# A change to a kernel

A Trainium2 kernel in Tile. Each change is traced through the code before it is run; then its result is given, and at the end why.

## The inputs

From the reference program:

~~~python
D_MODEL = 2048
BATCH = 1
SEQ = 256
DEPTH = 1
HEAD_DIM = 128
MOBA_HEADS = 8
MOBA_BLOCK = 256
MOBA_TOPK = 3
MOBA_Q_CHUNK = 32
SB_HEADS = 8
SB_Q_BLOCK = 128
POOL_WINDOWS = (2, 4, 8, 16)
POOL_GROUPS = len(POOL_WINDOWS)
POOL_GROUP = 256
POOL_WIDTH = POOL_GROUP * POOL_GROUPS
MOBA_WIDTH = MOBA_HEADS * HEAD_DIM
SB_WIDTH = SB_HEADS * HEAD_DIM
N_BRANCH = 3
IN_WIDTH = 3 * MOBA_WIDTH + POOL_WIDTH + 3 * SB_WIDTH + N_BRANCH * D_MODEL
D_FF = -(-8 * D_MODEL // (3 * 256)) * 256
REL_BUCKETS = 32
REL_MAX_EXACT = 16
REL_MAX_DIST = 2048
EPS = 1e-6
NEG = -1e30
kernel_name = "hybrid_moba_pool_stickbreak_block"
_drawn_inputs = setup_inputs
def setup_inputs(seed: int = 0) -> dict:
    key = jax.random.key(seed)
    ks = jax.random.split(key, 16)
    nrm = lambda k, shape, fan: jax.random.normal(k, shape, jnp.float32) * (fan ** -0.5)
    return {
        "x": jax.random.normal(ks[0], (BATCH, SEQ, D_MODEL), jnp.float32),
        "norm_mix": 1.0 + 0.02 * jax.random.normal(ks[1], (DEPTH, D_MODEL), jnp.float32),
        "norm_ffn": 1.0 + 0.02 * jax.random.normal(ks[2], (DEPTH, D_MODEL), jnp.float32),
        "w_in": nrm(ks[3], (DEPTH, D_MODEL, IN_WIDTH), D_MODEL),
        "w_pool": nrm(ks[4], (DEPTH, POOL_GROUPS, POOL_GROUP, POOL_GROUP), POOL_GROUP),
        "pool_scale": 1.0 + 0.02 * jax.random.normal(ks[5], (DEPTH, POOL_WIDTH), jnp.float32),
        "w_br_a": nrm(ks[6], (DEPTH, MOBA_WIDTH, D_MODEL), MOBA_WIDTH),
        "w_br_b": nrm(ks[7], (DEPTH, POOL_WIDTH, D_MODEL), POOL_WIDTH),
        "w_br_c": nrm(ks[8], (DEPTH, SB_WIDTH, D_MODEL), SB_WIDTH),
        "w_out": nrm(ks[9], (DEPTH, D_MODEL, D_MODEL), D_MODEL),
        "w_gate": nrm(ks[10], (DEPTH, D_MODEL, D_FF), D_MODEL),
        "w_up": nrm(ks[11], (DEPTH, D_MODEL, D_FF), D_MODEL),
        "w_down": nrm(ks[12], (DEPTH, D_FF, D_MODEL), D_FF),
        "rel_bias": 0.5 * jax.random.normal(ks[13], (MOBA_HEADS, REL_BUCKETS), jnp.float32),
        "norm_final": 1.0 + 0.02 * jax.random.normal(ks[14], (D_MODEL,), jnp.float32),
    }
def setup_inputs(seed=0):
    import zlib
    import numpy as np
    out = dict(_drawn_inputs(seed))
    spreads = {}
    factors = {'norm_mix': 4.138, 'norm_ffn': 12.543, 'pool_scale': 6.064, 'norm_final': 7.749}
    for name, (base, spread) in spreads.items():
        noise = np.random.default_rng([zlib.crc32(name.encode()), seed]).standard_normal(out[name].shape)
        drawn = base * np.exp(spread * noise) if base else spread * noise
        out[name] = __import__('jax').numpy.asarray(drawn.astype(out[name].dtype))
    for name, factor in factors.items():
        out[name] = (out[name] * factor).astype(out[name].dtype)
    return out
~~~

## The kernel

This version passes the check below. Lines that stand in the diff are not repeated here, as marked.

~~~python
from contextlib import ExitStack
import numpy as np
import concourse.bass as bass
import concourse.tile as tile
from concourse import mybir
from concourse._compat import with_exitstack
from concourse.masks import make_identity
F32 = mybir.dt.float32
F32R = mybir.dt.float32r
AF = mybir.ActivationFunctionType
OP = mybir.AluOpType
AX = mybir.AxisListType
P = 128
D_MODEL = 2048
SEQ = 256
HEAD_DIM = 128
HEADS = 8
WIDTH = HEADS * HEAD_DIM
POOL_WINDOWS = (2, 4, 8, 16)
POOL_GROUP = 256
D_FF = 5632
REL_BUCKETS = 32
REL_MAX_EXACT = 16
REL_MAX_DIST = 2048
EPS = 1e-6
NEG = -1e30
NT = SEQ // P
KT = D_MODEL // P
CH = 512
PARTS = ((0, 6), (6, 11))
def bucket_spans():
    n = np.arange(SEQ)
    nf = np.maximum(n, 1).astype(np.float32)
    large = REL_MAX_EXACT + (
        np.log(nf / REL_MAX_EXACT) / np.float32(np.log(REL_MAX_DIST / REL_MAX_EXACT))
        * (REL_BUCKETS - REL_MAX_EXACT)
    ).astype(np.int32)
    b = np.where(n < REL_MAX_EXACT, n, np.minimum(large, REL_BUCKETS - 1))
    return [(int(v), int(n[b == v].min()), int(n[b == v].max())) for v in np.unique(b)]
@with_exitstack
def trunk(ctx: ExitStack, tc: tile.TileContext, x, norm_mix, norm_ffn, w_in, w_pool, pool_scale,
          w_br_a, w_br_b, w_br_c, w_out, w_gate, w_up, w_down, rel_bias, norm_final, out):
    nc = tc.nc
    x, out = x[0], out[0]
    w_in, w_pool, w_out = w_in[0], w_pool[0], w_out[0]
    w_br = (w_br_a[0], w_br_b[0], w_br_c[0])
# ... lines 47 to 56 stand in the diff
        return f"{s}_{uid[0]}"
# ... lines 58 to 68 stand in the diff
            nc.vector.tensor_tensor(lo, src, f32(hi), OP.subtract)
# ... lines 70 to 79 stand in the diff
    nc.scalar.dma_start(nrows[32:40], pool_scale[0].rearrange("(k p) -> k p", p=P))
    rel = const.tile([HEADS, REL_BUCKETS], F32, name="rel")
    nc.scalar.dma_start(rel, rel_bias)
# ... lines 83 to 187 stand in the diff
            nc.gpsimd.tensor_copy(ext[:, SEQ - 1 - hi:SEQ - lo],
                                  rel[:, b:b + 1].to_broadcast([HEADS, hi - lo + 1]))
        ext_d = dram.tile([HEADS, 384], F32, name="ext_d")
        nc.gpsimd.dma_start(ext_d, ext)
        flipped = slot([HEADS, SEQ])
        nc.gpsimd.dma_start(flipped, bass.AP(tensor=ext_d.tensor, offset=ext_d.offset,
                                             ap=[[1, P], [384, HEADS], [1, SEQ]]))
        swap = const.tile([P, P], F32, name="swap")
# ... lines 196 to 292 stand in the diff
            for many, n in ((first, P + 16), (then, P)):
                b = bands[:, at:at + n]
                at += n
                nc.gpsimd.memset(b, 1.0 / w)
                if many is first:
                    for s in range(w - 1):
                        nc.gpsimd.memset(b[:, s:s + 1], 1.0 / (s + 1))
                nc.gpsimd.affine_select(out=b, in_=b, pattern=[[1, n]], base=0, channel_multiplier=-1,
                                        compare_op=OP.is_ge, fill=0.0)
                nc.gpsimd.affine_select(out=b, in_=b, pattern=[[-1, n]], base=w - 1, channel_multiplier=1,
# ... lines 303 to 318 stand in the diff
                nc.tensor.matmul(ps[:, i, :P + 16], u[:, 0, s], first[c2], start=True, stop=False,
                                 skip_group_check=True)
# ... lines 321 to 330 stand in the diff
                                     start=k == 0, stop=k == 1)
# ... lines 332 to 420 stand in the diff
def kernel(**inputs):
    import concourse.bacc as bacc
    from concourse.bass_utils import run_bass_kernel_spmd
    nc = bacc.Bacc("TRN2", target_bir_lowering=False, num_devices=1)
    arrays, args = {}, []
    for n in _INS:
        a = np.ascontiguousarray(inputs[n])
        arrays[f"in_{n}_dram"] = a
        args.append(nc.dram_tensor(f"in_{n}_dram", a.shape, mybir.dt.from_np(a.dtype), kind="ExternalInput").ap())
    for i, (shape, dtype) in enumerate(_OUTS):
        dt = mybir.dt.from_np(np.dtype(dtype))
        args.append(nc.dram_tensor(f"out_{i}_dram", shape, dt, kind="ExternalOutput").ap())
    with tile.TileContext(nc) as tc:
        trunk(tc, *args)
    r = run_bass_kernel_spmd(nc, [arrays], core_ids=[0])
    return r.results[0]["out_0_dram"]
~~~

## The check

Each version is built for the chip and then run in the instruction-level simulator with its race detector on. The run must end, and the outputs must be finite and agree with the reference within bounds. A version can fail by a data race, a semaphore race, a deadlock, NaN or inf, wrong values, a read of memory that it has not written, or a refusal by the build. The simulator fills memory that was never written with NaN and refuses most reads of bytes that still belong to an earlier tile. Tile gives a tile its slot at its first write; tiles of one tag take their slots in the order in which the code first writes them, while other ready work may be reordered; a deadlock over slots is found when the kernel is built.

## Change 1, to the kernel above

~~~diff
--- before.py
+++ after.py
@@ -47,10 +47,11 @@
     w_gate, w_up, w_down = w_gate[0], w_up[0], w_down[0]
     const = ctx.enter_context(tc.tile_pool(name="const", bufs=1))
     slots = ctx.enter_context(tc.tile_pool(name="slots", bufs=14))
-    wpool = ctx.enter_context(tc.tile_pool(name="wpool", bufs=3))
+    wpool = ctx.enter_context(tc.tile_pool(name="wpool", bufs=4))
     work = ctx.enter_context(tc.tile_pool(name="work", bufs=2))
     psum = ctx.enter_context(tc.tile_pool(name="psum", bufs=4, space=bass.MemoryType.PSUM))
     dram = ctx.enter_context(tc.tile_pool(name="dram", bufs=1, space=bass.MemoryType.DRAM))
+    ctx.enter_context(tc.manual_schedule())
     uid = [0]
     def name(s):
         uid[0] += 1
@@ -58,11 +59,19 @@
     def slot(shape, dt=F32):
         return slots.tile([P] + shape, dt, tag="slot", name=name("slot"))
     def wk():
-        return work.tile([P, CH], F32, tag="wk", name=name("wk"), bufs=5)
+        return work.tile([P, CH], F32, tag="wk", name=name("wk"), bufs=7)
+    def t3():
+        return work.tile([P, 768], F32, tag="t3", name=name("t3"), bufs=4)
     def bank(tag, bufs):
         return psum.tile([P, CH], F32, tag=tag, name=name(tag), bufs=bufs)
+    def tp():
+        return bank("tp", 2)
     def f32(ap):
         return ap.bitcast(F32)
+    def cols(n):
+        return slice(n * CH, (n + 1) * CH)
+    def toks(t):
+        return slice(t * P, (t + 1) * P)
     def split(hi, lo, src, scale=None):
         if scale is None:
             nc.scalar.activation(hi, src, AF.Copy)
@@ -70,10 +79,19 @@
         else:
             nc.scalar.activation(hi, src, AF.Copy, scale=scale)
             nc.vector.scalar_tensor_tensor(lo, src, scale, f32(hi), OP.mult, OP.subtract)
+    def branch():
+        return slot([HEADS, SEQ], F32R), slot([HEADS, SEQ], F32R)
+    class Halves:
+        def __init__(self, n=KT):
+            self.hi = [slot([8, SEQ], F32R) for _ in range(n // 8)]
+            self.lo = [slot([8, SEQ], F32R) for _ in range(n // 8)]
+        def __call__(self, kt):
+            return self.hi[kt // 8][:, kt % 8, :], self.lo[kt // 8][:, kt % 8, :]
     xt = [slot([D_MODEL]) for _ in range(NT)]
-    for c in range(4):
+    def load_x(c):
         for t in range(NT):
-            nc.sync.dma_start(xt[t][:, c * CH:(c + 1) * CH], x[t * P:(t + 1) * P, c * CH:(c + 1) * CH])
+            nc.sync.dma_start(xt[t][:, cols(c)], x[toks(t), cols(c)])
+    load_x(0)
     nrows = const.tile([40, P], F32, name="nrows")
     nc.scalar.dma_start(nrows[0:16], norm_mix[0].rearrange("(k p) -> k p", p=P))
     nc.scalar.dma_start(nrows[16:32], norm_ffn[0].rearrange("(k p) -> k p", p=P))
@@ -83,105 +101,173 @@
     ident = const.tile([P, P], F32, name="ident")
     make_identity(nc, ident)
     ncols = const.tile([P, 40], F32, name="ncols")
-    pt = bank("tp", 2)
+    pt = tp()
     nc.tensor.transpose(pt[:, :40], nrows, ident[:40, :40])
     nc.vector.tensor_copy(ncols, pt[:, :40])
-    eps_t = const.tile([P, 1], F32, name="eps_t")
-    nc.vector.memset(eps_t, EPS)
-    def rstd_of(ss, n, tag):
-        a = const.tile([P, 6], F32, name=name(tag))
-        if n > 1:
-            nc.vector.tensor_reduce(a[:, 0:1], ss, AX.X, OP.add)
-            ss = a[:, 0:1]
-        nc.vector.tensor_scalar(a[:, 1:2], ss, 1.0 / D_MODEL, EPS, OP.mult, OP.add)
-        nc.scalar.activation(a[:, 2:3], a[:, 1:2], AF.Sqrt)
-        nc.vector.reciprocal(a[:, 3:4], a[:, 2:3])
-        r = a[:, 3:4]
-        nc.vector.scalar_tensor_tensor(a[:, 4:5], r, r, a[:, 1:2], OP.mult, OP.mult)
-        nc.vector.tensor_scalar(a[:, 4:5], a[:, 4:5], -0.5, 1.5, OP.mult, OP.add)
-        nc.vector.tensor_mul(a[:, 5:6], r, a[:, 4:5])
-        return a[:, 5:6]
-    def transposed(dst_hi, dst_lo, srcs, scale=None):
-        pt = bank("tp", 2)
+    def rstd_of(a):
+        nc.vector.tensor_reduce(a[:, 4:5], a[:, 0:4], AX.X, OP.add)
+        nc.vector.tensor_scalar(a[:, 5:6], a[:, 4:5], 1.0 / D_MODEL, EPS, OP.mult, OP.add)
+        nc.scalar.activation(a[:, 6:7], a[:, 5:6], AF.Sqrt)
+        r = a[:, 7:8]
+        nc.vector.reciprocal(r, a[:, 6:7])
+        nc.vector.scalar_tensor_tensor(a[:, 8:9], r, r, a[:, 5:6], OP.mult, OP.mult)
+        nc.vector.tensor_scalar(a[:, 8:9], a[:, 8:9], -0.5, 1.5, OP.mult, OP.add)
+        nc.vector.tensor_mul(a[:, 9:10], r, a[:, 8:9])
+    def stat(tag):
+        return [const.tile([P, 10], F32, name=name(tag)) for _ in range(NT)]
+    def square_sum(dst, src):
+        nc.scalar.activation(wk(), src, AF.Square, accum_out=dst)
+    def transposed(dst, srcs, scale=None):
+        pt = tp()
         for t in range(NT):
-            nc.tensor.transpose(pt[:, t * P:(t + 1) * P], srcs[t], ident)
-        split(dst_hi, dst_lo, pt[:, :SEQ], scale)
-    class Halves:
-        def __init__(self, n=KT):
-            self.hi = [slot([8, SEQ], F32R) for _ in range(n // 8)]
-            self.lo = [slot([8, SEQ], F32R) for _ in range(n // 8)]
-        def at(self, kt):
-            return self.hi[kt // 8][:, kt % 8, :], self.lo[kt // 8][:, kt % 8, :]
+            nc.tensor.transpose(pt[:, toks(t)], srcs[t], ident)
+        split(*dst, pt[:, :SEQ], scale)
+    st1, st2, st3 = stat("st1"), stat("st2"), stat("st3")
+    rstd1 = [st1[t][:, 9:10] for t in range(NT)]
+    rstd2 = [st2[t][:, 9:10] for t in range(NT)]
+    rstd3 = [st3[t][:, 9:10] for t in range(NT)]
+    qscale = [const.tile([P, 1], F32, name=name("qs")) for _ in range(NT)]
     xT = Halves()
-    for kt in range(KT):
-        hi, lo = xT.at(kt)
-        transposed(hi, lo, [xt[t][:, kt * P:(kt + 1) * P] for t in range(NT)], ncols[:, kt:kt + 1])
-    rstd1, qscale = [], []
-    for t in range(NT):
-        ss = const.tile([P, 1], F32, name=name("ss"))
-        junk = slot([D_MODEL])
-        nc.scalar.activation(junk, xt[t], AF.Square, accum_out=ss)
-        rstd1.append(rstd_of(ss, 1, "rstd1"))
-        qs = const.tile([P, 1], F32, name=name("qs"))
-        nc.vector.tensor_scalar(qs, rstd1[t], HEAD_DIM ** -0.5, None, OP.mult)
-        qscale.append(qs)
-    def project(lhs, kts, w, row0, col0):
-        acc = [bank("acc", 4) for _ in range(NT)]
-        n = len(kts)
-        quads = [(i, min(4, n - i)) for i in range(0, n, 4)]
-        for i, m in quads:
-            raw = wpool.tile([P, 4, CH], F32, tag="raw", name=name("raw"), bufs=3)
-            src = w[row0 + i * P:row0 + (i + m) * P, col0:col0 + CH]
-            nc.sync.dma_start(raw[:, :m, :], src.rearrange("(j p) c -> p j c", p=P))
-            for h in range(0, m, 2):
-                k = min(2, m - h)
-                whi = wpool.tile([P, 2, CH], F32R, tag="whi", name=name("whi"), bufs=4)
-                wlo = wpool.tile([P, 2, CH], F32R, tag="wlo", name=name("wlo"), bufs=4)
-                split(whi[:, :k, :], wlo[:, :k, :], raw[:, h:h + k, :])
-                for j in range(k):
-                    hi, lo = lhs(kts[i + h + j])
-                    for t in range(NT):
-                        s = slice(t * P, (t + 1) * P)
-                        nc.tensor.matmul(acc[t], hi[:, s], whi[:, j, :], start=i + h + j == 0, stop=False)
-                        nc.tensor.matmul(acc[t], lo[:, s], whi[:, j, :], start=False, stop=False)
-                for j in range(k):
-                    hi, lo = lhs(kts[i + h + j])
-                    for t in range(NT):
-                        s = slice(t * P, (t + 1) * P)
-                        nc.tensor.matmul(acc[t], hi[:, s], wlo[:, j, :], start=False,
-                                         stop=i + h + j == n - 1)
-        return acc
-    def proj_in(col):
-        return project(xT.at, range(KT), w_in, 0, col)
-    def tokens_to_T(dst, acc, scales, c):
-        for t in range(NT):
-            y = wk()
-            nc.scalar.activation(y, acc[t], AF.Copy, scale=scales[t])
-            pt = bank("tp", 2)
-            for j in range(4):
-                nc.tensor.transpose(pt[:, j * P:(j + 1) * P], y[:, j * P:(j + 1) * P], ident)
-            nc.vector.tensor_copy(dst[:, 4 * c:4 * c + 4, t * P:(t + 1) * P],
-                                  pt.rearrange("p (h s) -> p h s", h=4))
-    def qkv(base):
-        qT, kT, v = slot([HEADS, SEQ]), slot([HEADS, SEQ]), slot([NT, WIDTH])
-        for c in range(2):
-            tokens_to_T(qT, proj_in(base + c * CH), qscale, c)
-        for c in range(2):
-            tokens_to_T(kT, proj_in(base + WIDTH + c * CH), rstd1, c)
-        for c in range(2):
-            acc = proj_in(base + 2 * WIDTH + c * CH)
-            for t in range(NT):
-                nc.scalar.activation(v[:, t, c * CH:(c + 1) * CH], acc[t], AF.Copy, scale=rstd1[t])
-        return qT, kT, v
+    def prepare_x(kt):
+        transposed(xT(kt), [xt[t][:, kt * P:(kt + 1) * P] for t in range(NT)], ncols[:, kt:kt + 1])
+    side = []
+    clock = [0]
+    def beside(gen, after=1, lag=2):
+        side.append([clock[0] + after, lag, gen])
+    def step_side():
+        for e in side:
+            if e[0] <= clock[0]:
+                side.remove(e)
+                try:
+                    next(e[2])
+                    e[0] = clock[0] + e[1]
+                    side.append(e)
+                except StopIteration:
+                    pass
+                return True
+        return False
+    def finish_side():
+        while side:
+            clock[0] += 1
+            step_side()
+    class Group:
+        def __init__(self, lhs, kts, w, row0, col0, after, before=None, whole=None, staggered=False):
+            self.lhs, self.kts, self.w, self.row0, self.col0 = lhs, list(kts), w, row0, col0
+            self.after, self.before, self.staggered = after, before, staggered
+            self.raw, self.cut = {}, {}
+    def fetch(g, i, parts=1):
+        if i % 4:
+            return
+        m = 4
+        raw = wpool.tile([P, m, CH], F32, tag="raw", name=name("raw"), bufs=3)
+        r = g.row0 + i * P
+        for p in range(parts):
+            k = m // parts
+            src = g.w[r + p * k * P:r + (p + 1) * k * P, g.col0:g.col0 + CH]
+            nc.sync.dma_start(raw[:, p * k:(p + 1) * k, :], src.rearrange("(j p) c -> p j c", p=P))
+        g.raw[i], g.raw[i + 2] = raw[:, 0:2, :], raw[:, 2:4, :]
+    def cut(g, i):
+        whi = wpool.tile([P, 2, CH], F32R, tag="whi", name=name("whi"))
+        wlo = wpool.tile([P, 2, CH], F32R, tag="wlo", name=name("wlo"))
+        split(whi, wlo, g.raw.pop(i))
+        g.cut[i] = whi, wlo
+    def multiply(g, i, ts=range(NT)):
+        whi, wlo = g.cut[i]
+        n = len(g.kts)
+        if i == 0 and 0 in ts:
+            g.acc = [bank("acc", 4) for _ in range(NT)]
+        lhs = g.lhs()
+        for j in range(2):
+            hi, lo = lhs(g.kts[i + j])
+            for t in ts:
+                nc.tensor.matmul(g.acc[t], hi[:, toks(t)], whi[:, j, :], start=i + j == 0, stop=False)
+                nc.tensor.matmul(g.acc[t], lo[:, toks(t)], whi[:, j, :], start=False, stop=False)
+        for j in range(2):
+            hi, lo = lhs(g.kts[i + j])
+            for t in ts:
+                nc.tensor.matmul(g.acc[t], hi[:, toks(t)], wlo[:, j, :], start=False, stop=i + j == n - 1)
+    def run(groups, startup):
+        units = [(g, i) for g in groups for i in range(0, len(g.kts), 2)]
+        done = {"fetch": 0, "cut": 0}
+        def advance(what, upto):
+            while done[what] < min(upto, len(units)):
+                u = done[what]
+                if what == "fetch":
+                    if u in (2, 4, 6):
+                        load_x(u // 2)
+                    fetch(*units[u], parts=2 if u < 2 else 1)
+                else:
+                    if u < KT // 2:
+                        prepare_x(2 * u)
+                        prepare_x(2 * u + 1)
+                    cut(*units[u])
+                done[what] += 1
+        j = 0
+        while j < len(units):
+            lead = 2 if j < KT // 2 - 2 else 4
+            advance("fetch", j + lead + (4 if j else 2))
+            advance("cut", j + lead)
+            g, i = units[j]
+            if i == 0 and g.before:
+                g.before()
+            if g.staggered and len(g.kts) - i == 8:
+                for t in range(NT):
+                    for k in range(4):
+                        multiply(g, i + 2 * k, [t])
+                    g.after(g.acc, t)
+                return
+            multiply(g, i)
+            if j in startup:
+                startup[j]()
+            if i + 2 == len(g.kts):
+                g.after(g.acc)
+            clock[0] += 1
+            step_side()
+            j += 1
+    def proj_in(col, after, before=None):
+        return Group(lambda: xT, range(KT), w_in, 0, col, after, before)
+    live = {}
+    def heads_T(key, base, c, scales):
+        def before():
+            if c == 0:
+                live[key] = slot([HEADS, SEQ])
+        def turn(ys):
+            for t in range(NT):
+                pt = tp()
+                for j in range(4):
+                    nc.tensor.transpose(pt[:, j * P:(j + 1) * P], ys[t][:, j * P:(j + 1) * P], ident)
+                nc.vector.tensor_copy(live[key][:, 4 * c:4 * c + 4, toks(t)], pt.rearrange("p (h s) -> p h s", h=4))
+                if t == 0:
+                    yield
+        def after(acc):
+            ys = [wk() for _ in range(NT)]
+            for t in range(NT):
+                nc.scalar.activation(ys[t], acc[t], AF.Copy, scale=scales[t])
+            beside(turn(ys), lag=1)
+        return proj_in(base + c * CH, after, before)
+    def tokens(key, base, c, then=None):
+        def before():
+            if c == 0:
+                live[key] = slot([NT, WIDTH])
+        def after(acc):
+            for t in range(NT):
+                nc.scalar.activation(live[key][:, t, cols(c)], acc[t], AF.Copy, scale=rstd1[t])
+            if then:
+                then()
+        return proj_in(base + c * CH, after, before)
+    def qkv(s, base, then):
+        return ([heads_T("q" + s, base, c, qscale) for c in range(2)]
+                + [heads_T("k" + s, base + WIDTH, c, rstd1) for c in range(2)]
+                + [tokens("v" + s, base + 2 * WIDTH, c, then if c else None) for c in range(2)])
     def weighted_values(y, hp, v, pA, pB):
-        py = bank("tp", 2).rearrange("p (h s) -> p h s", h=2)
+        py = tp().rearrange("p (h s) -> p h s", h=2)
         for i in range(2):
             h = 2 * hp + i
             s = slice(h * HEAD_DIM, (h + 1) * HEAD_DIM)
             nc.tensor.matmul(py[:, i, :], v[:, 0, s], pA[i], start=True, stop=False)
             nc.tensor.matmul(py[:, i, P:], v[:, 1, s], pB[i], start=False, stop=True)
         split(y[0][:, 2 * hp:2 * hp + 2, :], y[1][:, 2 * hp:2 * hp + 2, :], py)
-    def make_bias():
+    def bias_rows():
         ext = const.tile([HEADS, 384], F32, name="ext")
         nc.gpsimd.memset(ext, NEG)
         for b, lo, hi in bucket_spans():
@@ -196,97 +282,98 @@
         nc.gpsimd.memset(swap, 0.0)
         nc.gpsimd.affine_select(out=swap, in_=swap, pattern=[[1, P]], base=-(P - 1), channel_multiplier=1,
                                 compare_op=OP.not_equal, fill=1.0)
-        bias = slot([HEADS, SEQ])
+        return flipped, swap
+    def make_bias(flipped, swap):
+        live["bias"] = bias = slot([HEADS, SEQ])
         for hp in range(HEADS // 2):
-            pt = bank("tp", 2)
+            pt = tp()
             nc.tensor.matmul(pt, swap, flipped[:, 2 * hp:2 * hp + 2, :].rearrange("p h c -> p (h c)"),
                              start=True, stop=True)
             nc.vector.tensor_copy(bias[:, 2 * hp:2 * hp + 2, :], pt.rearrange("p (h c) -> p h c", h=2))
-        return bias
-    def block_attention(qT, kT, v, bias, y):
-        for hp in range(HEADS // 2):
-            s1 = bank("s", 2).rearrange("p (h c) -> p h c", h=2)
-            s0 = bank("s", 2)[:, :SEQ].rearrange("p (h c) -> p h c", h=2)
-            for i in range(2):
-                h = 2 * hp + i
-                nc.tensor.matmul(s1[:, i, :], qT[:, h, P:], kT[:, h, :], start=True, stop=True)
-                nc.tensor.matmul(s0[:, i, :], qT[:, h, :P], kT[:, h, :P], start=True, stop=True)
-            hs = slice(2 * hp, 2 * hp + 2)
-            lg = work.tile([P, 2, 384], F32, tag="t3", name=name("lg"), bufs=4)
-            nc.vector.tensor_tensor(lg[:, :, :SEQ], s1, bias[:, hs, :], OP.add)
-            nc.vector.tensor_tensor(lg[:, :, SEQ:], s0, bias[:, hs, P:], OP.add)
-            st = work.tile([P, 3, 4], F32, tag="st", name=name("st"))
-            nc.vector.tensor_reduce(st[:, 0, 0:2], lg[:, :, :SEQ], AX.X, OP.max, negate=True)
-            nc.vector.tensor_reduce(st[:, 0, 2:4], lg[:, :, SEQ:], AX.X, OP.max, negate=True)
-            pr = work.tile([P, 2, 384], F32, tag="t3", name=name("pr"), bufs=4)
-            for j, sl in ((0, slice(0, SEQ)), (2, slice(SEQ, 384))):
-                for i in range(2):
-                    nc.scalar.activation(pr[:, i, sl], lg[:, i, sl], AF.Exp, bias=st[:, 0, j + i:j + i + 1],
-                                         accum_out=st[:, 1, j + i:j + i + 1])
-            nc.vector.reciprocal(st[:, 2, :], st[:, 1, :])
-            for j, sl in ((0, slice(0, SEQ)), (2, slice(SEQ, 384))):
-                for i in range(2):
-                    nc.vector.tensor_scalar(pr[:, i, sl], pr[:, i, sl], st[:, 2, j + i:j + i + 1], None, OP.mult)
-            pA, pB = [], []
-            for i in range(2):
-                pt = bank("s", 2)
-                nc.tensor.transpose(pt[:, 0:P], pr[:, i, SEQ:384], ident)
-                nc.tensor.transpose(pt[:, P:2 * P], pr[:, i, 0:P], ident)
-                nc.tensor.transpose(pt[:, 2 * P:384], pr[:, i, P:2 * P], ident)
-                prT = work.tile([P, 384], F32, tag="prT", name=name("prT"), bufs=2)
-                nc.vector.tensor_copy(prT, pt[:, :384])
-                pA.append(prT[:, :SEQ])
-                pB.append(prT[:, SEQ:])
-            weighted_values(y, hp, v, pA, pB)
+            yield
+    def block_attention(hp):
+        qT, kT, v, bias, y = (live[k] for k in ("qa", "ka", "va", "bias", "ya"))
+        s1 = bank("s", 2).rearrange("p (h c) -> p h c", h=2)
+        s0 = bank("s", 2)[:, :SEQ].rearrange("p (h c) -> p h c", h=2)
+        for i in range(2):
+            h = 2 * hp + i
+            nc.tensor.matmul(s1[:, i, :], qT[:, h, P:], kT[:, h, :], start=True, stop=True)
+            nc.tensor.matmul(s0[:, i, :], qT[:, h, :P], kT[:, h, :P], start=True, stop=True)
+        hs = slice(2 * hp, 2 * hp + 2)
+        pr = t3().rearrange("p (h c) -> p h c", h=2)
+        nc.vector.tensor_tensor(pr[:, :, :SEQ], s1, bias[:, hs, :], OP.add)
+        nc.vector.tensor_tensor(pr[:, :, SEQ:], s0, bias[:, hs, P:], OP.add)
+        st = work.tile([P, 3, 4], F32, tag="st", name=name("st"), bufs=4)
+        nc.vector.tensor_reduce(st[:, 0, 0:2], pr[:, :, :SEQ], AX.X, OP.max, negate=True)
+        nc.vector.tensor_reduce(st[:, 0, 2:4], pr[:, :, SEQ:], AX.X, OP.max, negate=True)
+        parts = [(j + i, pr[:, i, sl]) for j, sl in ((0, slice(0, SEQ)), (2, slice(SEQ, 384))) for i in range(2)]
+        for j, p in parts:
+            nc.scalar.activation(p, p, AF.Exp, bias=st[:, 0, j:j + 1], accum_out=st[:, 1, j:j + 1])
+        yield
+        nc.vector.reciprocal(st[:, 2, :], st[:, 1, :])
+        for j, p in parts:
+            nc.vector.tensor_scalar(p, p, st[:, 2, j:j + 1], None, OP.mult)
+        yield
+        pA, pB = [], []
+        for i in range(2):
+            pt = bank("s", 2)
+            nc.tensor.transpose(pt[:, 0:P], pr[:, i, SEQ:384], ident)
+            nc.tensor.transpose(pt[:, P:2 * P], pr[:, i, 0:P], ident)
+            nc.tensor.transpose(pt[:, 2 * P:384], pr[:, i, P:2 * P], ident)
+            prT = work.tile([P, 384], F32, tag="prT", name=name("prT"), bufs=2)
+            nc.vector.tensor_copy(prT, pt[:, :384])
+            pA.append(prT[:, :SEQ])
+            pB.append(prT[:, SEQ:])
+        yield
+        weighted_values(y, hp, v, pA, pB)
+    tri = const.tile([P, P], F32, name="tri")
+    full = const.tile([P, P], F32, name="full")
     def stick_constants():
-        tri = const.tile([P, P], F32, name="tri")
         nc.gpsimd.memset(tri, -1.0)
         nc.gpsimd.affine_select(out=tri, in_=tri, pattern=[[-1, P]], base=0, channel_multiplier=1,
                                 compare_op=OP.is_ge, fill=0.0)
-        full = const.tile([P, P], F32, name="full")
         nc.gpsimd.memset(full, -1.0)
-        return tri, full
     def strictly_before(ap):
         nc.gpsimd.affine_select(out=ap, in_=ap, pattern=[[0, 2], [1, P]], base=0, channel_multiplier=-1,
                                 compare_op=OP.is_gt, fill=0.0)
-    def stick_attention(qT, kT, v, tri, full, y):
+    def stick_attention(hp):
+        qT, kT, v, y = (live[k] for k in ("qc", "kc", "vc", "yc"))
+        zA = bank("s", 2)
+        zB = bank("s", 2)[:, :SEQ]
+        zAh = zA.rearrange("p (h t) -> p h t", h=2)
+        zBh = zB.rearrange("p (h t) -> p h t", h=2)
+        for i in range(2):
+            h = 2 * hp + i
+            nc.tensor.matmul(zAh[:, i, :], kT[:, h, :P], qT[:, h, :], start=i == 0, stop=False,
+                             skip_group_check=True)
+            nc.tensor.matmul(zBh[:, i, :], kT[:, h, P:], qT[:, h, P:], start=i == 0, stop=False,
+                             skip_group_check=True)
+        e = t3()
+        eA = e[:, :CH].rearrange("p (h t) -> p h t", h=2)
+        eB = e[:, CH:].rearrange("p (h t) -> p h t", h=2)
+        nc.scalar.activation(e[:, :CH], zA, AF.Abs)
+        nc.scalar.activation(e[:, CH:], zB, AF.Abs)
+        nc.scalar.activation(e, e, AF.Exp, scale=-1.0)
+        nc.scalar.activation(e, e, AF.Ln, bias=1.0)
+        yield
+        nc.vector.scalar_tensor_tensor(e[:, :CH], zA, 0.0, e[:, :CH], OP.max, OP.add)
+        nc.vector.scalar_tensor_tensor(e[:, CH:], zB, 0.0, e[:, CH:], OP.max, OP.add)
+        strictly_before(eA[:, :, :P])
+        strictly_before(eB)
+        yield
+        for i in range(2):
+            nc.tensor.matmul(zAh[:, i, :], tri, eA[:, i, :], start=False, stop=False, skip_group_check=True)
+            nc.tensor.matmul(zAh[:, i, P:], full, eB[:, i, :], start=False, stop=i == 1, skip_group_check=True)
+            nc.tensor.matmul(zBh[:, i, :], tri, eB[:, i, :], start=False, stop=i == 1, skip_group_check=True)
+        nc.scalar.activation(e[:, :CH], zA, AF.Exp)
+        nc.scalar.activation(e[:, CH:], zB, AF.Exp)
+        strictly_before(eA[:, :, :P])
+        strictly_before(eB)
+        yield
+        weighted_values(y, hp, v, [eA[:, i, :] for i in range(2)], [eB[:, i, :] for i in range(2)])
+    def all_stick():
         for hp in range(HEADS // 2):
-            zA = bank("s", 2)
-            zB = bank("s", 2)[:, :SEQ]
-            zAh = zA.rearrange("p (h t) -> p h t", h=2)
-            zBh = zB.rearrange("p (h t) -> p h t", h=2)
-            for i in range(2):
-                h = 2 * hp + i
-                nc.tensor.matmul(zAh[:, i, :], kT[:, h, :P], qT[:, h, :], start=i == 0, stop=False,
-                                 skip_group_check=True)
-                nc.tensor.matmul(zBh[:, i, :], kT[:, h, P:], qT[:, h, P:], start=i == 0, stop=False,
-                                 skip_group_check=True)
-            e = work.tile([P, 768], F32, tag="t3", name=name("sb_e"), bufs=4)
-            sp = work.tile([P, 768], F32, tag="t3", name=name("sb_sp"), bufs=4)
-            nc.scalar.activation(e[:, :CH], zA, AF.Abs)
-            nc.scalar.activation(e[:, CH:], zB, AF.Abs)
-            nc.scalar.activation(e, e, AF.Exp, scale=-1.0)
-            nc.scalar.activation(e, e, AF.Ln, bias=1.0)
-            nc.vector.scalar_tensor_tensor(sp[:, :CH], zA, 0.0, e[:, :CH], OP.max, OP.add)
-            nc.vector.scalar_tensor_tensor(sp[:, CH:], zB, 0.0, e[:, CH:], OP.max, OP.add)
-            spA = sp[:, :CH].rearrange("p (h t) -> p h t", h=2)
-            spB = sp[:, CH:].rearrange("p (h t) -> p h t", h=2)
-            strictly_before(spA[:, :, :P])
-            strictly_before(spB)
-            for i in range(2):
-                nc.tensor.matmul(zAh[:, i, :], tri, spA[:, i, :], start=False, stop=False, skip_group_check=True)
-                nc.tensor.matmul(zAh[:, i, P:], full, spB[:, i, :], start=False, stop=i == 1,
-                                 skip_group_check=True)
-                nc.tensor.matmul(zBh[:, i, :], tri, spB[:, i, :], start=False, stop=i == 1,
-                                 skip_group_check=True)
-            a = work.tile([P, 768], F32, tag="t3", name=name("sb_a"), bufs=4)
-            nc.scalar.activation(a[:, :CH], zA, AF.Exp)
-            nc.scalar.activation(a[:, CH:], zB, AF.Exp)
-            aA = a[:, :CH].rearrange("p (h t) -> p h t", h=2)
-            aB = a[:, CH:].rearrange("p (h t) -> p h t", h=2)
-            strictly_before(aA[:, :, :P])
-            strictly_before(aB)
-            weighted_values(y, hp, v, [aA[:, i, :] for i in range(2)], [aB[:, i, :] for i in range(2)])
+            yield from stick_attention(hp)
     def window_matrices():
         first, then, bands, at = [], [], slot([D_MODEL]), 0
         for w in POOL_WINDOWS:
@@ -303,16 +390,15 @@
                                         compare_op=OP.is_ge, fill=0.0)
                 nc.gpsimd.tensor_tensor(b[:, :P], b[:, :P], ident, OP.subtract)
                 many.append(b)
-        return first, then
-    def pooling(base, y):
-        u = slot([NT, WIDTH])
-        for c in range(2):
-            acc = proj_in(base + c * CH)
-            for t in range(NT):
-                nc.scalar.activation(u[:, t, c * CH:(c + 1) * CH], acc[t], AF.Copy, scale=rstd1[t])
+        live["first"], live["then"] = first, then
+    def pooling():
+        live["yb"] = y = branch()
+        u, first, then = live["u"], live["first"], live["then"]
         pT = slot([HEADS, SEQ])
+        wp = slot([8, POOL_GROUP])
+        nc.sync.dma_start(wp, w_pool.rearrange("g (k p) d -> p (g k) d", p=P))
         for c2 in range(4):
-            ps = bank("tp", 2).rearrange("p (h s) -> p h s", h=2)
+            ps = tp().rearrange("p (h s) -> p h s", h=2)
             for i in range(2):
                 c = 2 * c2 + i
                 s = slice(c * P, (c + 1) * P)
@@ -321,10 +407,9 @@
                 nc.tensor.matmul(ps[:, i, P:], u[:, 1, s], then[c2], start=False, stop=True,
                                  skip_group_check=True)
             nc.vector.tensor_copy(pT[:, 2 * c2:2 * c2 + 2, :], ps)
-        wp = slot([8, POOL_GROUP])
-        nc.sync.dma_start(wp, w_pool.rearrange("g (k p) d -> p (g k) d", p=P))
+            yield
         for g in range(4):
-            ps = bank("tp", 2).rearrange("p (h s) -> p h s", h=2)
+            ps = tp().rearrange("p (h s) -> p h s", h=2)
             for i in range(2):
                 for k in range(2):
                     nc.tensor.matmul(ps[:, i, :], wp[:, 2 * g + k, i * P:(i + 1) * P], pT[:, 2 * g + k, :],
@@ -332,89 +417,155 @@
             for i in range(2):
                 c = 2 * g + i
                 split(y[0][:, c, :], y[1][:, c, :], ps[:, i, :], ncols[:, 32 + c:33 + c])
-    def branch():
-        return slot([HEADS, SEQ], F32R), slot([HEADS, SEQ], F32R)
-    first, then = window_matrices()
-    tri, full = stick_constants()
-    a_qkv = qkv(0)
-    bias = make_bias()
-    ya = branch()
-    block_attention(*a_qkv, bias, ya)
-    yb = branch()
-    pooling(3 * WIDTH, yb)
-    c_qkv = qkv(4 * WIDTH)
-    yc = branch()
-    stick_attention(*c_qkv, tri, full, yc)
-    mT = Halves()
+            yield
+    def start_block():
+        live["ya"] = branch()
+        for hp in range(HEADS // 2):
+            beside(block_attention(hp), after=1 + hp, lag=3)
+    def start_pooling():
+        beside(pooling(), lag=1)
+    def start_stick():
+        live["yc"] = branch()
+        beside(all_stick(), lag=1)
+    mT, h, hT = [], [], []
+    gates, m = {}, {}
+    def gate(n, b):
+        def after(acc):
+            gates[b] = g = [wk() for _ in range(NT)]
+            for t in range(NT):
+                nc.scalar.activation(g[t], acc[t], AF.Sigmoid, scale=rstd1[t])
+        return proj_in(7 * WIDTH + b * D_MODEL + n * CH, after)
+    def br(n, b):
+        key = ("ya", "yb", "yc")[b]
+        def lhs():
+            y = live[key]
+            return lambda kt: (y[0][:, kt, :], y[1][:, kt, :])
+        def before():
+            if n == 0:
+                finish_side()
+                if b == 0:
+                    mT.append(Halves())
+        def turn(m):
+            for j in range(4):
+                transposed(mT[0](4 * n + j), [m[t][:, j * P:(j + 1) * P] for t in range(NT)])
+                if j % 2:
+                    yield
+        def after(acc):
+            for t in range(NT):
+                g = gates[b][t]
+                if b == 0:
+                    m[t] = work.tile([P, CH], F32, tag="m", name=name("m"), bufs=2)
+                    nc.vector.tensor_mul(m[t], acc[t], g)
+                else:
+                    nc.vector.tensor_mul(g, acc[t], g)
+                    nc.vector.tensor_add(m[t], m[t], g)
+            if b == 2:
+                beside(turn(dict(m)), lag=1)
+        return Group(lhs, range(HEADS), w_br[b], 0, n * CH, after, before)
+    def output(n):
+        xr = []
+        def before():
+            if n == 0:
+                h.extend(slot([D_MODEL]) for _ in range(NT))
+                hT.append(Halves())
+            for t in range(NT):
+                xr.append(wk())
+                nc.sync.dma_start(xr[t], x[toks(t), cols(n)])
+        def turn():
+            for j in range(4):
+                kt = 4 * n + j
+                transposed(hT[0](kt), [h[t][:, kt * P:(kt + 1) * P] for t in range(NT)], ncols[:, 16 + kt:17 + kt])
+                if j % 2:
+                    yield
+        def after(acc):
+            for t in range(NT):
+                nc.vector.tensor_add(h[t][:, cols(n)], acc[t], xr[t])
+                square_sum(st2[t][:, n:n + 1], h[t][:, cols(n)])
+            beside(turn(), lag=1)
+            if n == 3:
+                for t in range(NT):
+                    rstd_of(st2[t])
+        return Group(lambda: mT[0], range(KT), w_out, 0, n * CH, after, before)
+    act, sg = {}, {}
+    gf = []
+    def load_gf():
+        gf.append(slot([D_MODEL]))
+        nc.sync.dma_start(gf[0], bass.AP(tensor=norm_final.tensor, offset=norm_final.offset,
+                                         ap=[[0, P], [1, D_MODEL]]))
+    def ff_gate(f):
+        def after(acc):
+            for t in range(NT):
+                sg[t] = wk()
+                nc.scalar.activation(sg[t], acc[t], AF.Silu, scale=rstd2[t])
+        return Group(lambda: hT[0], range(KT), w_gate, 0, f * CH, after)
+    def ff_up(f):
+        def turn(a):
+            for j in range(4):
+                transposed((act[f][:, j, :], act[f][:, 4 + j, :]), [a[t][:, j * P:(j + 1) * P] for t in range(NT)])
+                if j % 2:
+                    yield
+        def after(acc):
+            act[f] = slot([8, SEQ], F32R)
+            for t in range(NT):
+                nc.vector.scalar_tensor_tensor(sg[t], acc[t], rstd2[t], sg[t], OP.mult, OP.mult)
+            beside(turn(dict(sg)), lag=1)
+        return Group(lambda: hT[0], range(KT), w_up, 0, f * CH, after)
+    def down(part, n):
+        f0, f1 = PARTS[part]
+        last = part == len(PARTS) - 1
+        cs = cols(n)
+        def lhs():
+            return lambda kt: (act[kt // 4][:, kt % 4, :], act[kt // 4][:, 4 + kt % 4, :])
+        def before():
+            if part == 0 and n == 0:
+                load_gf()
+        def after(acc, *t):
+            for t in t or range(NT):
+                nc.vector.tensor_add(h[t][:, cs], acc[t], h[t][:, cs])
+                if last:
+                    square_sum(st3[t][:, n:n + 1], h[t][:, cs])
+                    if n < 3:
+                        nc.vector.tensor_mul(h[t][:, cs], h[t][:, cs], gf[0][:, cs])
+                    else:
+                        final_norm(t)
+        return Group(lhs, range(4 * f0, 4 * f1), w_down, f0 * CH, n * CH, after, before, staggered=last and n == 3)
+    def final_norm(t):
+        rstd_of(st3[t])
+        r = rstd3[t]
+        for n in (3, 1, 2, 0):
+            hn = h[t][:, cols(n)]
+            if n == 3:
+                nc.vector.scalar_tensor_tensor(hn, hn, r, gf[0][:, cols(n)], OP.mult, OP.mult)
+            elif n == 0:
+                nc.vector.tensor_scalar(hn, hn, r, None, OP.mult)
+            else:
+                nc.scalar.activation(hn, hn, AF.Copy, scale=r)
+            nc.sync.dma_start(out[toks(t), cols(n)], hn)
+    groups = qkv("a", 0, start_block)
+    groups += [tokens("u", 3 * WIDTH, c, start_pooling if c else None) for c in range(2)]
+    groups += qkv("c", 4 * WIDTH, start_stick)
     for n in range(D_MODEL // CH):
-        m = [work.tile([P, CH], F32, tag="m", name=name("m"), bufs=3) for _ in range(NT)]
-        for b, y in enumerate((ya, yb, yc)):
-            acc = proj_in(7 * WIDTH + b * D_MODEL + n * CH)
-            g = [wk() for _ in range(NT)]
-            for t in range(NT):
-                nc.scalar.activation(g[t], acc[t], AF.Sigmoid, scale=rstd1[t])
-            acc = project(lambda kt: (y[0][:, kt, :], y[1][:, kt, :]), range(HEADS), w_br[b], 0, n * CH)
-            for t in range(NT):
-                if b == 0:
-                    nc.vector.tensor_mul(m[t], acc[t], g[t])
-                else:
-                    nc.vector.tensor_mul(g[t], acc[t], g[t])
-                    nc.vector.tensor_add(m[t], m[t], g[t])
-        for j in range(4):
-            hi, lo = mT.at(4 * n + j)
-            transposed(hi, lo, [m[t][:, j * P:(j + 1) * P] for t in range(NT)])
-    h = [slot([D_MODEL]) for _ in range(NT)]
-    ss2 = [const.tile([P, 4], F32, name=name("ss2")) for _ in range(NT)]
-    hT = Halves()
-    for n in range(D_MODEL // CH):
-        cs = slice(n * CH, (n + 1) * CH)
-        acc = project(mT.at, range(KT), w_out, 0, n * CH)
+        groups += [gate(n, b) for b in range(3)] + [br(n, b) for b in range(3)]
+    groups += [output(n) for n in range(D_MODEL // CH)]
+    for part, (f0, f1) in enumerate(PARTS):
+        for f in range(f0, f1):
+            groups += [ff_gate(f), ff_up(f)]
+        groups += [down(part, n) for n in range(D_MODEL // CH)]
+    def first_norm():
         for t in range(NT):
-            xr = wk()
-            nc.sync.dma_start(xr, x[t * P:(t + 1) * P, cs])
-            nc.vector.tensor_add(h[t][:, cs], acc[t], xr)
-            junk = wk()
-            nc.scalar.activation(junk, h[t][:, cs], AF.Square, accum_out=ss2[t][:, n:n + 1])
-        for j in range(4):
-            kt = 4 * n + j
-            hi, lo = hT.at(kt)
-            transposed(hi, lo, [h[t][:, kt * P:(kt + 1) * P] for t in range(NT)], ncols[:, 16 + kt:17 + kt])
-    rstd2 = [rstd_of(ss2[t], 4, "rstd2") for t in range(NT)]
-    gf = slot([D_MODEL])
-    nc.sync.dma_start(gf, bass.AP(tensor=norm_final.tensor, offset=norm_final.offset, ap=[[0, P], [1, D_MODEL]]))
-    ss3 = [const.tile([P, 4], F32, name=name("ss3")) for _ in range(NT)]
-    for part, (f0, f1) in enumerate(PARTS):
-        act = {}
-        for f in range(f0, f1):
-            acc = project(hT.at, range(KT), w_gate, 0, f * CH)
-            sg = [wk() for _ in range(NT)]
-            for t in range(NT):
-                nc.scalar.activation(sg[t], acc[t], AF.Silu, scale=rstd2[t])
-            acc = project(hT.at, range(KT), w_up, 0, f * CH)
-            act[f] = slot([8, SEQ], F32R)
-            for t in range(NT):
-                nc.vector.scalar_tensor_tensor(sg[t], acc[t], rstd2[t], sg[t], OP.mult, OP.mult)
-            for j in range(4):
-                transposed(act[f][:, j, :], act[f][:, 4 + j, :], [sg[t][:, j * P:(j + 1) * P] for t in range(NT)])
-        for n in range(D_MODEL // CH):
-            cs = slice(n * CH, (n + 1) * CH)
-            acc = project(lambda kt: (act[kt // 4][:, kt % 4, :], act[kt // 4][:, 4 + kt % 4, :]),
-                          range(4 * f0, 4 * f1), w_down, f0 * CH, n * CH)
-            for t in range(NT):
-                nc.vector.tensor_add(h[t][:, cs], acc[t], h[t][:, cs])
-                if part == len(PARTS) - 1:
-                    junk = wk()
-                    nc.scalar.activation(junk, h[t][:, cs], AF.Square, accum_out=ss3[t][:, n:n + 1])
-                    nc.vector.tensor_mul(h[t][:, cs], h[t][:, cs], gf[:, cs])
-    for t in range(NT):
-        r = rstd_of(ss3[t], 4, "rstd3")
-        for n in range(D_MODEL // CH):
-            cs = slice(n * CH, (n + 1) * CH)
-            if n % 2:
-                nc.scalar.activation(h[t][:, cs], h[t][:, cs], AF.Copy, scale=r)
-            else:
-                nc.vector.tensor_scalar(h[t][:, cs], h[t][:, cs], r, None, OP.mult)
-            (nc.sync if n % 2 else nc.scalar).dma_start(out[t * P:(t + 1) * P, cs], h[t][:, cs])
+            rstd_of(st1[t])
+            nc.vector.tensor_scalar(qscale[t], rstd1[t], HEAD_DIM ** -0.5, None, OP.mult)
+    def squares(c):
+        for t in range(NT):
+            square_sum(st1[t][:, c:c + 1], xt[t][:, cols(c)])
+        if c == 3:
+            first_norm()
+    startup = {c + 3: (lambda c=c: squares(c)) for c in range(4)}
+    flipped, swap = bias_rows()
+    stick_constants()
+    beside(make_bias(flipped, swap), after=10, lag=2)
+    beside((window_matrices() for _ in range(1)), after=14)
+    run(groups, startup)
 _INS = ["x", "norm_mix", "norm_ffn", "w_in", "w_pool", "pool_scale", "w_br_a", "w_br_b", "w_br_c",
         "w_out", "w_gate", "w_up", "w_down", "rel_bias", "norm_final"]
 _OUTS = [((1, SEQ, D_MODEL), "float32")]
~~~

### Trace

1. Hunks in order.
- Pools: `wpool` 3→4 (tags `whi`, `wlo` take this default), `tc.manual_schedule()` added.
- Helpers: `wk` bufs 5→7, `t3` [P,768] bufs 4, `tp` bufs 2.
- `branch` and `Halves` moved up; `load_x(c)` loads one 512-column chunk of `xt`.
- `rstd_of` on [P,10] tiles; `Group`, `fetch`, `cut`, `multiply`, `run`; a `side` queue of generators.
- `make_bias`, `block_attention`, `stick_attention` become generators, in place on one `t3` tile; `st` bufs 4.
- `window_matrices` and `pooling` go through `live`; `wp` loaded earlier.
- Gates, branches, output and feed-forward become groups; `m` bufs 3→2; staggered last group.

2. SBUF per partition, in KiB. `slot` 14×8 = 112; `raw` 3×8 = 24; `whi`, `wlo` 2×4×4 = 32; `wk` 7×2 = 14; `t3` 4×3 = 12; `prT` 2×1.5 = 3; `m` 2×2 = 4. That is 201 KiB = 205824 bytes. `st` adds 4×48 = 192. `const`: `nrows`, `ident`, `swap`, `tri`, `full` 2560; `ext` 1536; `rel` 128; `ncols` 160; six stat tiles 240; `qs` 8; sum 4632. Total 210648 against the about 208 KiB (212992 bytes) that the Trainium skill's "SBUF — State Buffer" gives as usable. The old version held `wk` 10 and `m` 6 KiB, so growth is 2 KiB, and about 2.3 KB is left for padding. PSUM stays `acc` 4 + `tp` 2 + `s` 2 = 8 banks.

3. Is `xt` loaded before it is read? At j=0, `lead`=2 and fetch advances to 4: u=2 calls `load_x(1)`. At j=1 fetch reaches 1+2+4 = 7, so `load_x(2)` and `load_x(3)` are both traced. Cut at j=0 covers u=0,1, kt 0..3, chunk 0. `squares(c)` runs at j=3..6, `first_norm` at j=6, and the first `after` with `qscale` at j=7. Columns 0..3 of `st1` are written before `a[:, 0:4]` is reduced.

4. `raw` and cut slots. A `raw` tile covers two units. At j≥6 fetch reaches j+8 and cut j+4. For even j, fetch adds unit j+7 (no tile); for odd j it adds unit j+7, even, a new tile. Take j=7: tile for unit 14 is written when units up to 9 are cut (cut reached 10 at j=6). Uncut tiles: units 10-11, 12-13, and the new one, three in three slots. At j=6, fetch goes from 11 to 14 with cut at 7: live tiles are 6-7, 8-9, 10-11, and unit 12 asks for a fourth. It waits for the slot of tile 6-7, freed by `cut` of unit 7, traced later on ScalarE and VectorE. That `split` needs a `whi` slot and `prepare_x(14)`, `prepare_x(15)`; `xt` is loaded earlier on the sync queue, so nothing it needs sits behind the waiting DMA. `whi`: units j..j+3 live, four in four.

5. Do deferred transposes come before the matmuls that read them? The clock during unit j is j, and `step_side` runs after the increment. `beside(..., after=1)` is therefore due at the end of the same iteration. `br.turn` yields at j=1 and j=3: the first `next` does j=0,1, the second j=2,3. For n=3, b=2: kt 12,13 are traced at once, kt 14,15 after the first unit of `output(0)`, which reads them in its eighth unit. `output(3).turn` and `ff_gate(0)` follow the same pattern. `ff_up(5)`: `act[5]` is kt 20..23, read in units 10,11 of `down(0,0)`. These close.

6. Key transposes against attention. `start_block` fires at j=47; the `ka` turns queued at j=31 compete only with `make_bias` (clock 10..18) and `window_matrices` (14), long finished. `start_stick` at j=111 likewise follows `kc`.

7. Block attention, four generators due at clocks 48, 49, 50, 51, lag 3, one step per clock. The list is scanned in order and a stepped entry goes to the end. Clock 48: hp0 stage 1 (due 51). 49: hp1 stage 1. 50: hp2. 51: list is hp3, hp0, ..., so hp3 stage 1. Clocks 52-55: stage 2 for hp0..3. Clocks 56-59: stage 3 for hp0..3. Clocks 60-63: stage 4. `t3` holds four `pr` in four slots, `st` four in four. The `s` banks `s1`, `s0` are read within stage 1, so they free.

8. `prT` has `bufs=2`, and stage 3 writes two tiles per generator: `nc.vector.tensor_copy(prT, pt[:, :384])` for i=0,1. Their readers are the matmuls in `weighted_values(y, hp, v, pA, pB)`, after the `yield`. Clock 56: hp0 takes both slots. Clock 57: is hp0 due? It is due at 59 and sits at the end of the list, so hp1 runs stage 3. Its two copies need slots held by hp0's tiles, which free only after hp0's `weighted_values`, traced at clock 60.

9. Can that wait be met? Suppose each engine keeps trace order, which the name `manual_schedule` suggests. The Trainium skill's "PSUM — Partial Sum Buffer" states that VectorE's queue is strict FIFO and that matmuls start and complete in program order. Clock 57: hp1's transposes fill both `s` banks; its first `prT` copy blocks VectorE awaiting hp0's matmuls at clock 60. Ahead of those on TensorE stand hp2's transposes of clock 58, which need an `s` bank. Both banks hold hp1's `pt`, freed only by hp1's copies, which are blocked. The cycle: hp1 copy → hp0 `weighted_values` → hp2 transposes → `s` bank → hp1 copy. A second loop passes through `multiply` of later units, whose `wlo` comes from VectorE subtractions queued behind the blocked copy: `cut` of unit 60 is traced at j=57, after clock 57, and unit 60 multiplies after clock 60, so this one alone does not close. The first cycle suffices.

10. Would reordering of ready work dissolve it? hp0's `weighted_values` needs only its `prT`, `va` and a `tp` bank. The `tp` tile before it in tag order belongs to the `va`-era turns, already done; no `tp` write lies between clocks 48 and 60. A free scheduler could lift those matmuls ahead of hp2's transposes. The deadlock thus depends on trace order being kept, which is the evident purpose of the hand interleaving by `clock` and `side`.

11. `slot` count at the attention: `xT` 4, `qa`, `ka`, `va`, `bias`, `bands`, `u`, `ya` 2 = 12 at most; `xt` and `flipped` are freed. Pooling at clock 64 adds `pT`, `wp`, `yb` 2 after `qa`, `ka`, `bias` free and with `qc` arriving at j=64; `va` frees at clock 63. Live: 4+`bands`+`u`+2+`pT`+`wp`+`qc`+2 = 13, then `kc` after pooling ends. It fits.

12. `wk` in the gate phase: three gates hold six tiles until `br(n,b)`; the seventh is spare. `gates[0]` frees at `br(n,0)`. `m` bufs 2: the next `m` is written four groups after `turn` has read the old pair. `all_stick` is sequential, so the two `s` banks held across yields meet no competitor.

13. Final group: 20 kts, `len - i == 8` at i=12, units 12..18 are all cut (j..j+3). Chunks 0..2 already carry `gf`; chunk 3 takes `r` and `gf` together; squares precede the scaling. Values match the old code.

14. Weighing. Space fits narrowly, and reads follow their writes everywhere traced. The fault is the four-way interleave of `block_attention` against two `prT` slots: hp1 needs slots that only later-traced matmuls release, with hp2's transposes standing between. With the order fixed this is a slot cycle, and the build should report it. A pass needs the scheduler to lift hp0's matmuls; a refusal for space is the lesser risk. The forecast is a deadlock.

Verdict before the run: it deadlocks (chance of passing: 17 in 100).

### Result

The version deadlocked.

~~~text
DeadlockException: Deadlock detected!
Tile prT_258_1518 (needed by I-1519, InstTensorCopy from kernel.py::324) is waiting for a slot of tag 'prT' of pool 'work' (bufs=2); all of that tag's slots are held by prT_250_1488, prT_252_1494.
Tile s_264_1544 (needed by I-1545, InstMatmult from kernel.py::320) is waiting for a slot of tag 's' of pool 'psum' (bufs=2); all of that tag's slots are held by s_257_1514, s_259_1520.
Tile whi_275_1586 (needed by I-1588, InstActivation from kernel.py::77) is waiting for a slot of tag 'whi' of pool 'wpool' (bufs=4); all of that tag's slots are held by whi_247_1466, whi_253_1496, whi_262_1528, whi_268_1556.
Tile raw_274_1584 (needed by I-1585, InstDMACopy from kernel.py::167) is waiting for a slot of tag 'raw' of pool 'wpool' (bufs=3); all of that tag's slots are held by raw_241_1420, raw_246_1464, raw_261_1526.
If the tiles on a line above must be live at the same time, raise bufs= for their tag or give some of them another tag.
  line 584, in kernel: with tile.TileContext(nc) as tc:
~~~

## Trying a fix

Steps 8 and 9 found this. `prT_250_1488` and `prT_252_1494` are the pair of hp0, `prT_258_1518` is the copy of hp1, and `s_264_1544` is the blocked transpose of hp2. The repair must release each pair before another generator writes; four pairs would not fit SBUF.

~~~diff
--- before.py
+++ after.py
@@ -325,5 +325,4 @@
             pA.append(prT[:, :SEQ])
             pB.append(prT[:, SEQ:])
-        yield
         weighted_values(y, hp, v, pA, pB)
     tri = const.tile([P, P], F32, name="tri")
~~~

Without the last `yield`, the matmuls that read a `prT` pair are traced before the next generator's copies, so two slots suffice. The scores and softmax stages stay interleaved. The pairs of `s` banks also turn over inside one step, and `ya` is written four clocks earlier. No tile grows. Remaining risks are the exactly full 14 slots when `mT` begins beside `xT` and three branches, the narrow SBUF margin, and races in code never yet run. Chance of passing: 80 in 100.

The patched version passed the check.

The pass confirms that `prT` needs no more slots once its readers are traced with its writers. The patch cures the fault, but gives up the yield between the probability copies and the value matmuls, so no projection unit is traced between them. The other yields remain. "The repair must release each pair" is too strong: copying into `pr` would need no pair. "The exactly full 14 slots when `mT` begins" is early: a slot is taken at the first write, so chunk n = 0 takes only two `mT` slots, 12 in all with `xT` and the three branches. The 14 are full when chunk n = 2 writes the second pair. No other printed place needs mending. The patched version was not run on a chip.

## Why change 1 failed

The deciding rule is that a slot frees only after its tile's readers have run, and here those readers stood in the traced order behind a write that waited for the slot, and on TensorE behind hp2's transposes, which needed an `s` bank that only hp1's blocked copies could free. The slot count comes from the code. That the traced order is kept under `tc.manual_schedule()` is inferred from the message, and the pass agrees with it.

The old kernel had the same `prT` lines with `bufs=2`, but called `weighted_values` straight after the two copies, before the next pair was written.

On the chip nothing is reached, since the build stops first.

On a chip. The build stops while the instructions are being ordered, so no program exists and nothing reaches a chip.

The trace in hindsight. Steps 8 and 9 decided it. Step 9 rested on a guess about `manual_schedule`; the deadlock settles the doubt of steps 9 and 10, since hp0's matmuls were not lifted.

Step 6 is right that `start_stick` fires at j=111, which is 14×8−1. It is false in "`make_bias` (clock 10..18)": `window_matrices` takes clock 14, so `make_bias` steps at 10, 12, 15 and 17 and ends at 19, still long before j=31. Step 11 is false in "`qc` arriving at j=64": that is the `slot` call, and `qc` takes its slot at its first write, at clock 73, after pooling ends, so 13 is an overcount. Step 13 holds; its "units 12..18" are the offsets i = 12, 14, 16, 18 of four units.

No second fault showed: the patched version keeps every buffer count of the change and passes, so the narrow space total of step 2 fits.

To carry over. When generators are interleaved by hand in a fixed trace order, count for each pool tag the tiles that stay live across a `yield`, times the generators in flight, plus any further tiles of that tag that one step needs, against `bufs`. If the count exceeds it, check whether the reader that frees a slot is traced behind the write that waits for one.
